# A change to a kernel

A Trainium2 kernel in Tile for eight cores. Each change is traced through the code before it is run; then its result is given, and at the end why.

## The inputs

From the reference program:

~~~python
D_MODEL = 2048
BATCH = 1
SEQ = 256
DEPTH = 1
GRID_W = 64
NA_HEAD_DIM = 64
NA_WIDTH = D_MODEL // 2
NA_HEADS = NA_WIDTH // NA_HEAD_DIM
NA_WIN_ROWS = 8
NA_WIN_COLS = 16
HG_KEY_DIM = 128
HG_VAL_DIM = 128
HG_WIDTH = D_MODEL // 2
HG_HEADS = HG_WIDTH // HG_VAL_DIM
HG_KEY_WIDTH = HG_HEADS * HG_KEY_DIM
HG_CHUNK = 64
N_BRANCHES = 2
NORM_EPS = 1e-6
IN_COLS = 4 * NA_WIDTH + 3 * HG_KEY_WIDTH + 2 * HG_WIDTH + N_BRANCHES * D_MODEL
kernel_name = "hybrid_natten_hgrn2_gated_merge_encoder"
_drawn_inputs = setup_float32
def setup_float32(seed: int = 0) -> dict:
    key = jax.random.key(0)
    ks = jax.random.split(key, 11)
    f32 = jnp.float32
    nrm = lambda k, s: jax.random.normal(k, s, f32)
    x = nrm(ks[0], (BATCH, SEQ, D_MODEL))
    norm_pre_w = 1.0 + 0.02 * nrm(ks[1], (DEPTH, D_MODEL))
    w_in = nrm(ks[2], (DEPTH, D_MODEL, IN_COLS)) * D_MODEL ** -0.5
    b_gate = 0.02 * nrm(ks[3], (DEPTH, N_BRANCHES * D_MODEL))
    na_rel_bias = 0.1 * nrm(ks[4], (DEPTH, NA_HEADS, 2 * NA_WIN_ROWS - 1, 2 * NA_WIN_COLS - 1))
    hg_lb_logits = 0.5 * nrm(ks[5], (DEPTH + 1, 2, HG_KEY_WIDTH))
    hg_norm_w = 1.0 + 0.02 * nrm(ks[6], (DEPTH, HG_WIDTH))
    w_branch = nrm(ks[7], (DEPTH, NA_WIDTH + HG_WIDTH, D_MODEL)) * NA_WIDTH ** -0.5
    w_out = nrm(ks[8], (DEPTH, D_MODEL, D_MODEL)) * D_MODEL ** -0.5
    norm_post_w = 1.0 + 0.02 * nrm(ks[9], (DEPTH, D_MODEL))
    return {"x": x, "norm_pre_w": norm_pre_w, "w_in": w_in, "b_gate": b_gate,
            "na_rel_bias": na_rel_bias, "hg_lb_logits": hg_lb_logits, "hg_norm_w": hg_norm_w,
            "w_branch": w_branch, "w_out": w_out, "norm_post_w": norm_post_w}
def setup_float32(seed=0):
    import zlib
    import numpy as np
    out = dict(_drawn_inputs(seed))
    spreads = {}
    factors = {'b_gate': 8.0, 'na_rel_bias': 12.269, 'hg_norm_w': 11.446, 'norm_post_w': 11.275}
    for name, (base, spread) in spreads.items():
        noise = np.random.default_rng([zlib.crc32(name.encode()), seed]).standard_normal(out[name].shape)
        drawn = base * np.exp(spread * noise) if base else spread * noise
        out[name] = __import__('jax').numpy.asarray(drawn.astype(out[name].dtype))
    for name, factor in factors.items():
        out[name] = (out[name] * factor).astype(out[name].dtype)
    return out
def setup_inputs():
    return {k: jnp.asarray(v).astype(jnp.bfloat16) for k, v in setup_float32(0).items()}
~~~

## The kernel

This version passes the check below.

~~~python
from contextlib import ExitStack
import concourse.bass as bass
import concourse.tile as tile
from concourse import mybir
BF = mybir.dt.bfloat16
F32 = mybir.dt.float32
I8 = mybir.dt.int8
ACT = mybir.ActivationFunctionType
ALU = mybir.AluOpType
AX = mybir.AxisListType
GROUP = [list(range(8))]
ALL8 = ("core_a", "core_b", "hbm")
T = 256
D = 2048
KC = 16
EPS = 1e-6
CLAMP = -40.0
def input_shard_spec():
    return {
        "na_rel_bias": (None, ALL8, None, None),
        "hg_lb_logits": (None, None, ALL8),
        "hg_norm_w": (None, ALL8),
        "w_branch": (None, None, ALL8),
        "w_out": (None, None, ALL8),
        "norm_post_w": (None, ALL8),
    }
def kernel(tc, ins, outs):
    nc = tc.nc
    V, S, G, PE, SP = nc.vector, nc.scalar, nc.gpsimd, nc.tensor, nc.sync
    x, w_in = ins["x"], ins["w_in"]
    out = outs[0]
    PSUM = bass.MemoryType.PSUM
    with tc.tile_pool(name="sb", bufs=1) as sb, tc.tile_pool(name="wk", bufs=2) as wk, tc.tile_pool(
        name="ps", bufs=2, space=PSUM
    ) as ps, tc.tile_pool(name="pg", bufs=2, space=PSUM) as pgp, ExitStack() as sched:
        ptx = ExitStack()
        ptp = ptx.enter_context(tc.tile_pool(name="pt", bufs=1, space=PSUM))
        pools, turns = [ps], [0]
        def bank(dt=F32):
            p = pools[turns[0] // 2 % len(pools)]
            turns[0] += 1
            return p.tile([128, 512 if dt == F32 else 1024], dt, name="bank", tag="bank")
        def gbank():
            return pgp.tile([128, 512], F32, name="gbank", tag="gbank")
        def lbank():
            return plp.tile([128, 512], F32, name="lbank", tag="lbank")
        sched.enter_context(tc.manual_schedule())
        epst = sb.tile([128, 1], F32, name="epst")
        G.memset(epst[:], EPS)
        one1 = sb.tile([128, 1], F32, name="one1")
        G.memset(one1[:], 1.0)
        def rsqrt(dst, src, scale):
            S.activation(out=dst, in_=src, func=ACT.Ln, scale=scale, bias=epst[:, 0:1])
            S.activation(out=dst, in_=dst, func=ACT.Exp, scale=-0.5)
        zz = sb.tile([128, 512], BF, name="zz")
        V.memset(zz[:], 0.0)
        xs = [[sb.tile([128, 1024], BF, name=f"xs{tt}{h}") for h in range(2)] for tt in range(2)]
        vec = sb.tile([KC, 128], BF, name="vec")
        vec2 = sb.tile([9, 128], BF, name="vec2")
        S.dma_start(out=vec[:], in_=ins["norm_pre_w"][0, :].rearrange("(k p) -> k p", p=128))
        for h in range(2):
            for tt in range(2):
                (SP, S)[h].dma_start(out=xs[tt][h][:], in_=x[0, tt * 128 : (tt + 1) * 128, h * 1024 : (h + 1) * 1024])
        S.preload_act_table_set("natural_log_exp_and_others")
        pid = SP.partition_id()
        vpid = V.partition_id()
        def split(name, n):
            return [sb.tile([128, KC // 2, n], BF, name=f"{name}{h}") for h in range(2)]
        def of(t):
            return lambda k: t[k // 8][:, k % 8, :]
        def load_cols(t, base, parts=(0, 1)):
            n = t[0].shape[2]
            for h in parts:
                SP.dma_start(
                    out=t[h][:],
                    in_=w_in[0, h * 1024 : (h + 1) * 1024, bass.ds(pid * n + base, n)].rearrange("(k p) c -> p k c", p=128),
                )
        def load_rows(t, src, k0, n):
            SP.dma_start(out=t[:], in_=ins[src][0, k0 * 128 : (k0 + n) * 128, :].rearrange("(k p) c -> p k c", p=128))
        def load_wb(i, k0, n):
            load_rows(t_wb[i], "w_branch", k0, n)
        def hold(*tiles):
            for t in tiles:
                G.memset(t[:, 0, 0:1], 0.0)
        def load_sec(dst, col, k0=0, n=8):
            SP.dma_start(
                out=dst[:],
                in_=w_in[0, bass.ds((pid % 2) * 1024 + k0 * 128, n * 128), bass.ds((pid // 2) * 1024 + col, 256)].rearrange("(k p) c -> p k c", p=128),
            )
        (t_hz,) = (split(n, 128) for n in ("w_hz",))
        w_hg = [None] * 2 + [sb.tile([128, 8, 256], BF, name=f"w_hg{j}") for j in range(2, 4)]
        w_h3 = [[sb.tile([128, 4, 256], BF, name=f"w_h3{j}{i}") for i in range(2)] for j in range(2)]
        w_na = [sb.tile([128, 8, 256], BF, name=f"w_na{j}") for j in range(4)]
        t_gb = w_hg[2:4]
        t_wo = split("wo", 256)
        t_wb = [sb.tile([128, n, 256], BF, name=f"wb{n}{i}") for i, n in enumerate((4, 4, 8))]
        t_ga = [sb.tile([128, n, 256], BF, name=f"w_ga{n}{i}") for i, n in enumerate((2, 2, 4, 8))]
        w_hz, w_gb, wo = (of(t) for t in (t_hz, t_gb, t_wo))
        w_ga = lambda k: t_ga[k // 2][:, k % 2, :] if k < 4 else t_ga[2][:, k - 4, :] if k < 8 else t_ga[3][:, k - 8, :]
        wb = lambda k: t_wb[k // 4][:, k % 4, :] if k < 8 else t_wb[2][:, k - 8, :]
        def load_ga(i, k0, n):
            SP.dma_start(out=t_ga[i][:], in_=w_in[0, k0 * 128 : (k0 + n) * 128, bass.ds(pid * 256 + 9216, 256)].rearrange("(k p) c -> p k c", p=128))
        load_ga(0, 0, 2)
        load_ga(1, 2, 2)
        load_ga(2, 4, 4)
        for i in range(2):
            load_sec(w_h3[0][i], 4096, 4 * i, 4)
        SP.dma_start(out=vec2[0:4, :], in_=ins["hg_lb_logits"][:, :, :].rearrange("l d p -> (l d) p"))
        SP.dma_start(out=vec2[4:5, :], in_=ins["hg_norm_w"][:, :])
        for b in range(2):
            SP.dma_start(out=vec2[5 + 2 * b : 7 + 2 * b, :], in_=ins["b_gate"][0, bass.ds(pid * 256 + 2048 * b, 256)].rearrange("(c p) -> c p", p=128))
        for i in range(2):
            load_sec(w_h3[1][i], 4096 + 256, 4 * i, 4)
        for j in range(2, 4):
            load_sec(w_hg[j], 4096 + j * 256)
        for j in range(3):
            load_sec(w_na[j], j * 256)
        NBW = 5 * 31 + 64
        nbx = sb.tile([128, 2, NBW], BF, name="nbx")
        nb = sb.tile([128, 2, 6, 64], BF, name="nb")
        for r in range(2):
            SP.dma_start(
                out=nbx[r * 64 : r * 64 + 64, :, :],
                in_=bass.AP(tensor=ins["na_rel_bias"], offset=(5 - r) * 31 - 48, ap=[[1, 64], [465, 2], [1, NBW]]),
            )
        ident = sb.tile([128, 128], BF, name="ident")
        G.memset(ident[:], 1.0)
        G.affine_select(out=ident[:], in_=ident[:], pattern=[[-1, 128]], compare_op=ALU.is_equal, fill=0.0, base=0, channel_multiplier=1)
        scs = sb.tile([128, 8], F32, name="scs")
        G.memset(scs[:], 1.0)
        G.memset(scs[:, 0:2], 0.125)
        scl = sb.tile([128, 1], F32, name="scl")
        V.tensor_copy(scl[:], scs[:, bass.ds(vpid, 1)])
        oEa = [sb.tile([128, 8, 128], BF, name=f"oEa{tt}") for tt in range(2)]
        oEb = [sb.tile([128, 8, 128], BF, name=f"oEb{tt}") for tt in range(2)]
        yE = [[sb.tile([128, 8, 128], BF, name=f"yE{tt}{c}") for c in range(2)] for tt in range(2)]
        zE = [[sb.tile([128, 8, 128], BF, name=f"zE{tt}{n}") for n in range(2)] for tt in range(2)]
        sE = [sb.tile([128, 8, 2], BF, name=f"sE{tt}") for tt in range(2)]
        ra = sb.tile([128, 8, T], BF, name="ra")
        rah = sb.tile([128, 8, T], BF, name="rah")
        bufs = oEa + oEb + yE[0] + yE[1] + zE[0] + zE[1] + sE + [ra, rah]
        cc = sched.enter_context(tc.collective(replica_groups=GROUP, shared_outs=[t[:] for t in bufs], sems=len(bufs)))
        used = []
        def gather(dst, src, **pat):
            sem = cc.sems[len(used)]
            used.append(sem)
            inc = cc.remote_dma_broadcast_einops(dst, src, remote_sem=sem, **(pat or {"repeat": "R p f -> S p R f"}))
            cc.wait_inc(sem, inc, acquire=[dst])
        ones = sb.tile([128, 128], BF, name="ones")
        G.memset(ones[:], 1.0)
        z16 = sb.tile([128, 2, 2, T], BF, name="z16")
        G.memset(z16[:], 0.0)
        lf1 = sb.tile([128, 2, 32], F32, name="lf1")
        lf2 = sb.tile([128, 2, 32], F32, name="lf2")
        G.memset(lf1[:], 0.0)
        G.memset(lf2[:], 0.0)
        qz = sb.tile([128, 2, T], BF, name="qz")
        G.memset(qz[:], 0.0)
        mf = sb.tile([128, 2, 2, 16], I8, name="mf")
        mb = sb.tile([128, 2, 2, 16], I8, name="mb")
        for m_, sgn in ((mf, 1), (mb, -1)):
            G.memset(m_[:], 1)
            for b in range(4):
                blk = m_[32 * b : 32 * b + 32, :, :, :]
                G.affine_select(out=blk, in_=blk, pattern=[[0, 2], [16 * sgn, 2], [sgn, 16]], compare_op=ALU.is_ge, fill=0.0, base=0, channel_multiplier=-sgn)
                if sgn == 1:
                    G.affine_select(out=blk, in_=blk, pattern=[[0, 2], [-16, 2], [0, 16]], compare_op=ALU.is_ge, fill=0.0, base=0, channel_multiplier=1)
                else:
                    G.affine_select(out=blk, in_=blk, pattern=[[0, 2], [16, 2], [0, 16]], compare_op=ALU.is_ge, fill=0.0, base=15, channel_multiplier=-1)
        flip = sb.tile([128, 128], BF, name="flip")
        G.memset(flip[:], 0.0)
        for p0 in (0, 64):
            G.memset(flip[p0 : p0 + 64, p0 : p0 + 64], 1.0)
            G.affine_select(out=flip[p0 : p0 + 64, p0 : p0 + 64], in_=flip[p0 : p0 + 64, p0 : p0 + 64], pattern=[[1, 64]], compare_op=ALU.is_equal, fill=0.0, base=-63, channel_multiplier=1)
        mk = sb.tile([128, 6, 64], BF, name="mk")
        G.memset(mk[:], 0.0)
        for p0 in (0, 64):
            lo, hi = mk[p0 : p0 + 64, :, 0:48], mk[p0 : p0 + 64, :, 16:64]
            G.affine_select(out=lo, in_=lo, pattern=[[0, 6], [1, 48]], compare_op=ALU.is_ge, fill=-1e30, base=-55, channel_multiplier=1)
            G.affine_select(out=hi, in_=hi, pattern=[[0, 6], [-1, 48]], compare_op=ALU.is_ge, fill=-1e30, base=54, channel_multiplier=-1)
        xT = sb.tile([128, KC, T], BF, name="xT")
        ss = sb.tile([128, 2, 4], F32, name="ss")
        rs = sb.tile([128, 2], F32, name="rs")
        vecf = sb.tile([128, KC], F32, name="vecf")
        npwf = vecf
        pwm = bank()
        for _ in range(5):
            PE.matmul(pwm[:], lhsT=zz[:, 0:128], rhs=zz[:], start=True, stop=True)
        V.memset(ss[:], 0.0)
        junk = [sb.tile([128, 1024], BF, name=f"junk{e}") for e in range(2)]
        def sq_s(tt, h, j, c0=0, c1=1024):
            S.activation(out=junk[0][:, c0:c1], in_=xs[tt][h][:, c0:c1], func=ACT.Square, accum_out=ss[:, tt, j : j + 1])
        def sq_v(tt, h, j, c0=0, c1=1024):
            V.scalar_tensor_tensor(out=junk[1][:, c0:c1], in0=xs[tt][h][:, c0:c1], scalar=1.0, in1=xs[tt][h][:, c0:c1], op0=ALU.mult, op1=ALU.mult, accum_out=ss[:, tt, j : j + 1])
        pnw = bank(BF)
        pts = [ptp.tile([128, 4, T], BF, name=f"pt{b}") for b in range(4)]
        def xpose(tt, b):
            for kk in range(4):
                k = b % 2 * 4 + kk
                PE.transpose(pts[b][:, kk, tt * 128 : tt * 128 + 128], xs[tt][b // 2][:, k * 128 : (k + 1) * 128], ident[:])
        def xevac_v(b):
            V.tensor_tensor(out=xT[:, b * 4 : b * 4 + 4, :], in0=pts[b][:], in1=vecf[:, b * 4 : b * 4 + 4].unsqueeze(2).to_broadcast([128, 4, T]), op=ALU.mult)
        def xevac_s(b):
            for kk in range(4):
                k = b * 4 + kk
                S.activation(out=xT[:, k, :], in_=pts[b][:, kk, :], func=ACT.Copy, scale=vecf[:, k : k + 1])
        xTh = sb.tile([128, 8, T], BF, name="xTh")
        def xhalf(b):
            V.tensor_copy(xTh[:, b * 4 : b * 4 + 4, :], xT[:, bass.ds((vpid % 2) * 8 + b * 4, 4), :])
        PE.transpose(pnw[:, 0:KC], vec[:], ident[0:KC, 0:KC])
        V.tensor_copy(vecf[:, 0:KC], pnw[:, 0:KC])
        xpose(0, 0)
        xpose(0, 1)
        for tt, b in ((1, 0), (1, 1), (0, 2), (0, 3), (1, 2), (1, 3)):
            xpose(tt, b)
        dl = sb.tile([128, 2, 2], F32, name="dl")
        sq_s(0, 0, 0)
        sq_v(1, 0, 0, 0, 512)
        sq_s(1, 0, 2, 512, 1024)
        xevac_v(0)
        xevac_s(1)
        xevac_v(2)
        xevac_s(3)
        xhalf(0)
        sq_s(1, 1, 1)
        sq_v(0, 1, 1, 0, 512)
        rrow = sb.tile([128, T], F32, name="rrow")
        def times_rrow(dst, src, n, E=V):
            E.tensor_tensor(out=dst, in0=src, in1=bass.AP(tensor=rrow[:].tensor, offset=rrow[:].offset, ap=[list(rrow[:].ap[0]), [0, n], [1, T]]), op=ALU.mult)
        vecg = sb.tile([128, 9], F32, name="vecg")
        def rrow_mm():
            pr = bank()
            for tt in range(2):
                for e in range(2):
                    PE.matmul(pr[:, tt * 128 : tt * 128 + 128], lhsT=ones[:], rhs=dg[:, tt, e, :], start=(e == 0), stop=(e == 1))
            PE.matmul(pr[:, 256:265], lhsT=vec2[:], rhs=ident[0:9, 0:9], start=True, stop=True)
            S.copy(rrow[:], pr[:, 0:T])
            S.copy(vecg[:], pr[:, 256:265])
        def projT(dst, w, k0=0, k1=KC):
            for k in range(k0, k1):
                PE.matmul(dst, lhsT=w(k), rhs=xT[:, k, :], start=(k == 0), stop=(k == KC - 1))
        def sec_mm(w, rhs, p, dds=(0, 1)):
            for dd in dds:
                for k in range(8):
                    PE.matmul(p[dd], lhsT=w(k)[:, dd * 128 : dd * 128 + 128], rhs=rhs[:, k, :], start=(k == 0), stop=(k == 7))
        def two(split=False):
            p = bank()
            return [p[:, 0:T], bank()[:, 0:T] if split else p[:, T : 2 * T]]
        ph = sb.tile([128, 8, T], BF, name="ph")
        xTn = sb.tile([128, 8, T], BF, name="xTn")
        gt = [[sb.tile([128, T], F32, name=f"gt{b}{c}") for c in range(2)] for b in range(2)]
        def gate_mm(pg, c, wg, h):
            for k in range(4 * h, 4 * h + 4):
                PE.matmul(pg[:, 0:T], lhsT=wg(k)[:, c * 128 : c * 128 + 128], rhs=xT[:, k, :], start=(k == 0), stop=(k == KC - 1))
        def gate_pre(b, c, pg):
            V.tensor_tensor(out=gt[b][c][:], in0=pg[:, 0:T], in1=rrow[:], op=ALU.mult)
        def gate_tanh(b, c):
            S.activation(out=gt[b][c][:], in_=gt[b][c][:], func=ACT.Tanh, scale=0.5, bias=bgf[:, 2 * b + c : 2 * b + c + 1])
        pga = [gbank(), gbank()]
        for q in range(2):
            for c in range(2):
                gate_mm(pga[c], c, w_ga, q)
        bank()
        xhalf(1)
        sq_v(0, 1, 2, 512, 1024)
        V.tensor_reduce(out=rs[:], in_=ss[:], axis=AX.X, op=ALU.add)
        rsqrt(rs[:], rs[:], 1.0 / D)
        dg = sb.tile([128, 2, 2, 128], BF, name="dg")
        S.activation(out=dg[:, 0, 0, :], in_=ident[:], func=ACT.Copy, scale=rs[:, 0:1])
        V.tensor_scalar(out=dg[:, 1, 0, :], in0=ident[:], scalar1=rs[:, 1:2], scalar2=None, op0=ALU.mult)
        for tt in (1, 0):
            V.scalar_tensor_tensor(out=dg[:, tt, 1, :], in0=ident[:], scalar=rs[:, tt : tt + 1], in1=dg[:, tt, 0, :], op0=ALU.mult, op1=ALU.subtract)
        p0 = two(True)
        for k in range(8):
            for dd in range(2):
                PE.matmul(p0[dd], lhsT=w_h3[0][k // 4][:, k % 4, dd * 128 : dd * 128 + 128], rhs=xTh[:, k, :], start=(k == 0), stop=(k == 7))
        ptx.close()
        pools.append(sched.enter_context(tc.tile_pool(name="pm", bufs=2, space=PSUM)))
        turns[0] = 2
        plp = sched.enter_context(tc.tile_pool(name="pl", bufs=2, space=PSUM))
        def evac_h(j, p):
            for dd in range(2):
                times_rrow(ph[:, 2 * j + dd : 2 * j + dd + 1, :], p[dd].unsqueeze(1), 1)
        p1 = two()
        sec_mm(lambda k: w_h3[1][k // 4][:, k % 4, :], xTh, p1, (0,))
        rrow_mm()
        evac_h(0, p0)
        sec_mm(lambda k: w_h3[1][k // 4][:, k % 4, :], xTh, p1, (1,))
        times_rrow(xTn[:, 0:4, :], xTh[:, 0:4, :], 4)
        times_rrow(xTn[:, 4:8, :], xTh[:, 4:8, :], 4, G)
        evac_h(1, p1)
        for j in (2, 3):
            p = two(True)
            sec_mm(lambda k: w_hg[j][:, k, :], xTh, p)
            evac_h(j, p)
        V.tensor_tensor(out=dl[:, 0, :], in0=vecg[:, 2:4], in1=vecg[:, 0:2], op=ALU.subtract)
        V.tensor_tensor(out=dl[:, 1, :], in0=vecg[:, 0:2], in1=vecg[:, 2:4], op=ALU.subtract)
        S.activation(out=dl[:], in_=dl[:], func=ACT.Exp)
        lb2 = sb.tile([128, 2, 2], F32, name="lb2")
        V.tensor_scalar(out=lb2[:], in0=dl[:], scalar1=1.0, scalar2=None, op0=ALU.add)
        V.reciprocal(out=lb2[:], in_=lb2[:])
        lnol = sb.tile([128, 2], F32, name="lnol")
        S.activation(out=lnol[:], in_=lb2[:, 1, :], func=ACT.Ln)
        gather(rah[:], ph[:], rearrange="R p s f -> s p R f")
        hold(w_na[3])
        load_sec(w_na[3], 768)
        load_cols(t_hz, 8192)
        load_ga(3, 8, 8)
        load_wb(0, 0, 4)
        qk = sb.tile([128, 3, T], F32, name="qk")
        ZW = 264
        Z = sb.tile([128, 2, ZW], F32, name="Z")
        V.memset(Z[:, :, 0:1], 0.0)
        zt = Z[:]
        fst = [None, None]
        rahs = rah[:].rearrange("p (s m) t -> p s m t", m=2)
        def forget_a(d):
            fl = wk.tile([128, T], F32, name="fl")
            fst[d] = fl
            V.tensor_tensor(out=fl[:], in0=rahs[:, 1 + d, 0, :], in1=rahs[:, 1 + d, 1, :], op=ALU.add)
            V.tensor_scalar(out=fl[:], in0=fl[:], scalar1=CLAMP, scalar2=None, op0=ALU.max)
        def forget_b():
            es = [[wk.tile([128, T], F32, name=f"e{i}") for i in range(3)] for d in range(2)]
            for d in range(2):
                S.activation(out=es[d][0][:], in_=fst[d][:], func=ACT.Exp, scale=-1.0)
            for d in range(2):
                e, l1, l2 = es[d]
                S.activation(out=l1[:], in_=e[:], func=ACT.Ln, bias=one1[:, 0:1])
                S.activation(out=l2[:], in_=e[:], func=ACT.Ln, scale=lb2[:, 0, d : d + 1], bias=one1[:, 0:1])
                V.tensor_tensor_scan(out=Z[:, d, 1 : 1 + T], data0=l2[:], data1=l1[:], initial=0.0, op0=ALU.add, op1=ALU.subtract)
                G.tensor_tensor(out=fst[d][:], in0=fst[d][:], in1=l1[:], op=ALU.add)
            for d in range(2):
                S.activation(out=qk[:, 2 * d, :], in_=fst[d][:], func=ACT.Exp, scale=-1.0, bias=lnol[:, d : d + 1])
        def zap(off, dims):
            return bass.AP(tensor=zt.tensor, offset=zt.offset + off, ap=[list(zt.ap[0])] + dims)
        def rel(dst, blk, ref):
            n = T // blk
            V.tensor_tensor(
                out=dst.rearrange("p d (n b) -> p d n b", b=blk),
                in0=zap(1, [[ZW - 1, 2], [blk, n], [1, blk]]),
                in1=zap(ref, [[ZW, 2], [blk, n], [0, blk]]),
                op=ALU.subtract)
        lvl, dvs = {}, {}
        def level_a(B):
            level_rel(B)
            level_exp(B)
        def level_rel(B):
            dv = sb.tile([128, 2, T], F32, name=f"dv{B}")
            dvs[B] = dv
            rel(dv[:], 2 * B, B)
        zn = sb.tile([128, 2, 1], F32, name="zn")
        def level_top():
            dv = sb.tile([128, 2, T], F32, name="dv128")
            dvs[128] = dv
            for d in range(2):
                y = 1 - d
                S.activation(out=dv[:, d, 0:128], in_=Z[:, d, y : y + 128], func=ACT.Exp, scale=-1.0, bias=Z[:, d, 128:129])
                S.activation(out=dv[:, d, 128:256], in_=Z[:, d, y + 128 : y + 256], func=ACT.Exp, bias=zn[:, d, :])
        def level_exp(B):
            dvv = dvs[B][:].rearrange("p d (n h b) -> p (d n) h b", h=2, b=B)
            S.activation(out=dvv[:, :, 0, :], in_=dvv[:, :, 0, :], func=ACT.Exp, scale=-1.0)
            S.activation(out=dvv[:, :, 1, :], in_=dvv[:, :, 1, :], func=ACT.Exp, scale=1.0)
        def level_b(B):
            dv5 = dvs[B][:].rearrange("p d (n h b) -> p d n h b", h=2, b=B)
            q5 = qk[:].rearrange("p d (n h b) -> p d n h b", h=2, b=B)
            if B > 16:
                L = sb.tile([128, 2, T], BF, name=f"L{B}")
                L5 = L[:].rearrange("p d (n h b) -> p d n h b", h=2, b=B)
                V.tensor_tensor(out=L5[:, :, :, 0, :], in0=dv5[:, :, :, 0, :], in1=q5[:, 0:2, :, 0, :], op=ALU.mult)
                G.tensor_tensor(out=L5[:, :, :, 1, :], in0=dv5[:, :, :, 1, :], in1=q5[:, 1:3, :, 1, :], op=ALU.mult)
                lvl[B] = L
            else:
                zv = z16[:].rearrange("p d w (n h b) -> p d w n h b", h=2, b=16)
                for d in range(2):
                    V.tensor_tensor(out=zv[:, d, d, :, 0, :], in0=dv5[:, d, :, 0, :], in1=q5[:, d, :, 0, :], op=ALU.mult)
                    G.tensor_tensor(out=zv[:, d, 1 - d, :, 1, :], in0=dv5[:, d, :, 1, :], in1=q5[:, d + 1, :, 1, :], op=ALU.mult)
        def level_mm(B):
            L = lvl[B]
            for n in range(T // (2 * B)):
                lo, mid, hi = n * 2 * B, n * 2 * B + B, (n + 1) * 2 * B
                for d in range(2):
                    s0, s1 = (lo, mid) if d == 0 else (mid, hi)
                    t0, t1 = (mid, hi) if d == 0 else (lo, mid)
                    PE.matmul(ppv[s0 % 128 : s0 % 128 + B, s0 // 128, t0:t1], lhsT=L[:, d, s0:s1], rhs=L[:, d, t0:t1], start=True, stop=True)
        pa = sb.tile([128, 8, T], BF, name="pa")
        def na_mm(j, engines):
            p = two(j == 3)
            sec_mm(lambda k: w_na[j][:, k, :], xTn, p)
            for dd, e in enumerate(engines):
                if e == "s":
                    S.activation(out=pa[:, 2 * j + dd, :], in_=p[dd], func=ACT.Copy, scale=scl[:, 0:1])
                else:
                    V.tensor_scalar(out=pa[:, 2 * j + dd, :], in0=p[dd], scalar1=scl[:, 0:1], scalar2=None, op0=ALU.mult)
        def turn(dst, r4):
            for kt in range(2):
                for m in range(2):
                    PE.matmul(dst[:, kt * 128 : kt * 128 + 128], lhsT=r4[:, m, kt * 128 : kt * 128 + 128], rhs=ident[:], start=(m == 0), stop=(m == 1))
        na_mm(0, "ss")
        for d in range(2):
            forget_a(d)
        na_mm(1, "vv")
        forget_b()
        na_mm(2, "vs")
        for h in range(2):
            G.tensor_tensor(
                out=nb[:, h, :, :], in0=bass.AP(tensor=nbx[:].tensor, offset=nbx[:].offset + h * NBW, ap=[list(nbx[:].ap[0]), [31, 6], [1, 64]]),
                in1=mk[:], op=ALU.add)
        level_rel(64)
        V.tensor_scalar(out=zn[:], in0=Z[:, :, 128:129], scalar1=-1.0, scalar2=None, op0=ALU.mult)
        V.tensor_tensor(out=qk[:, 1, :], in0=rahs[:, 0, 0, :], in1=rahs[:, 0, 1, :], op=ALU.add)
        na_mm(3, "sv")
        level_top()
        level_rel(32)
        gather(ra[:], pa[:], rearrange="R p s f -> s p R f")
        hold(*t_gb)
        load_cols(t_gb, 9216 + 2048)
        load_wb(1, 4, 4)
        load_wb(2, 8, 8)
        wpost = sb.tile([128, 256], BF, name="wpost")
        SP.dma_start(out=wpost[:], in_=bass.AP(tensor=ins["norm_post_w"], offset=0, ap=[[0, 128], [1, 256]]))
        for h in range(2):
            load_rows(t_wo[h], "w_out", 8 * h, 8)
        hv = sb.tile([128, 2, 128], BF, name="hv")
        pv = lbank()
        pp = lbank()
        ppv = pp[:].rearrange("p (a t) -> p a t", t=T)
        za = sb.tile([128, T], F32, name="za")
        zb = sb.tile([128, T], F32, name="zb")
        sga = sb.tile([128, T], F32, name="sga")
        sgb = sb.tile([128, T], F32, name="sgb")
        oTb = sb.tile([128, T], BF, name="oTb")
        ras = ra[:].rearrange("p (s m) t -> p s m t", m=2)
        kT = sb.tile([128, T], BF, name="kT")
        def qadd(h):
            hs = slice(h * 64, h * 64 + 64)
            V.tensor_tensor(out=qz[hs, h, :], in0=ras[hs, 0, 0, :], in1=ras[hs, 0, 1, :], op=ALU.add)
        def sigmoid_clamped(dst, z):
            S.activation(out=dst, in_=z, func=ACT.Exp, scale=-1.0)
            S.activation(out=dst, in_=dst, func=ACT.Ln, bias=one1[:, 0:1])
            S.activation(out=dst, in_=dst, func=ACT.Exp, scale=-1.0)
        pz = bank()
        projT(pz[:, 0:T], w_hz, 0, KC)
        bank()
        turn(pv, rahs[:, 3, :, :])
        gate_mm(pga[0], 0, w_ga, 2)
        level_b(128)
        level_exp(64)
        level_rel(16)
        level_exp(32)
        level_b(64)
        level_exp(16)
        S.copy(hv[:].rearrange("p k d -> p (k d)"), pv[:, 0:T])
        V.tensor_tensor(out=zb[:], in0=pz[:, 0:T], in1=rrow[:], op=ALU.mult)
        V.tensor_scalar(out=zb[:], in0=zb[:], scalar1=CLAMP, scalar2=None, op0=ALU.max)
        sigmoid_clamped(sgb[:], zb[:])
        qadd(0)
        V.tensor_tensor(out=kT[:], in0=ras[:, 1, 0, :], in1=ras[:, 1, 1, :], op=ALU.add)
        qadd(1)
        bgf = sb.tile([128, 4], F32, name="bgf")
        V.tensor_scalar(out=bgf[:], in0=vecg[:, 5:9], scalar1=0.5, scalar2=None, op0=ALU.mult)
        pw = bank()
        turn(pw, ras[:, 2, :, :])
        av = sb.tile([128, 2, 128], BF, name="av")
        S.copy(av[:], pw[:, 0:T].rearrange("p (k d) -> p k d", k=2))
        sps, mxs, pes, sms = [], [], [], []
        for qt in range(2):
            sp = bank()
            spv = sp[:].rearrange("p (h t) -> p h t", t=T)
            sps.append(spv)
            PE.matmul(spv[:, :, :].rearrange("p h (j c) -> p h j c", c=64), lhsT=flip[:], rhs=nb[:, :, 2 - 2 * qt : 6 - 2 * qt, :], start=True, stop=False)
        for qt in range(2):
            for h in range(2):
                PE.matmul(sps[qt][:, h, :], lhsT=qz[:, h, qt * 128 : qt * 128 + 128], rhs=kT[:], start=False, stop=(h == 1))
        dm = sb.tile([128, 2, T], F32, name="dm")
        rel(dm[:], 16, 8)
        V.tensor_scalar(out=dm[:], in0=dm[:], scalar1=-80.0, scalar2=80.0, op0=ALU.max, op1=ALU.min)
        ep = sb.tile([128, 2, T], F32, name="ep")
        en = sb.tile([128, 2, T], F32, name="en")
        S.activation(out=ep[:], in_=dm[:], func=ACT.Exp)
        S.activation(out=en[:], in_=dm[:], func=ACT.Exp, scale=-1.0)
        for qt in range(2):
            spv = sps[qt]
            mx = wk.tile([128, 2], F32, name="mx")
            V.tensor_reduce(out=mx[:], in_=spv, axis=AX.X, op=ALU.max, negate=True)
            mxs.append(mx)
            pe = wk.tile([128, 2, T], BF, name="pe")
            sm = wk.tile([128, 2], F32, name="sm")
            pes.append(pe)
            sms.append(sm)
            for h in range(2):
                S.activation(out=pe[:, h, :], in_=spv[:, h, :], func=ACT.Exp, bias=mx[:, h : h + 1], accum_out=sm[:, h : h + 1])
        G.tensor_tensor(out=za[:], in0=ras[:, 3, 0, :], in1=ras[:, 3, 1, :], op=ALU.add)
        G.tensor_scalar(out=za[:], in0=za[:], scalar1=CLAMP, scalar2=None, op0=ALU.max)
        level_b(32)
        level_b(16)
        lq = sb.tile([128, 2, T], BF, name="lq")
        lk = sb.tile([128, 2, T], BF, name="lk")
        V.tensor_tensor(out=lq[:, 0, :], in0=ep[:, 0, :], in1=qk[:, 1, :], op=ALU.mult)
        G.tensor_tensor(out=lk[:, 1, :], in0=ep[:, 1, :], in1=qk[:, 2, :], op=ALU.mult)
        V.tensor_tensor(out=lk[:, 0, :], in0=en[:, 0, :], in1=qk[:, 0, :], op=ALU.mult)
        G.tensor_tensor(out=lq[:, 1, :], in0=en[:, 1, :], in1=qk[:, 1, :], op=ALU.mult)
        G.tensor_tensor(out=zb[:], in0=zb[:], in1=sgb[:], op=ALU.mult)
        gate_mm(pga[0], 0, w_ga, 3)
        for B in (128, 64):
            level_mm(B)
        for h in (2, 3):
            gate_mm(pga[1], 1, w_ga, h)
        pgb = [bank()]
        gate_mm(pgb[0], 0, w_gb, 0)
        level_mm(32)
        pl = lbank()
        plv = pl[:, 0:128].rearrange("p (v a t) -> p v a t", v=2, a=2)
        for a in range(2):
            for b in range(4):
                c0 = a * 128 + b * 32
                o = slice(b * 32, b * 32 + 32)
                for d in range(2):
                    PE.matmul(ppv[o, a, c0 : c0 + 32], lhsT=z16[:, d, 0, c0 : c0 + 32], rhs=z16[:, d, 1, c0 : c0 + 32], start=(d == 0), stop=(d == 1))
        gate_mm(pgb[0], 0, w_gb, 1)
        for a in range(2):
            for b in range(4):
                c0 = a * 128 + b * 32
                o = slice(b * 32, b * 32 + 32)
                for d in range(2):
                    PE.matmul(plv[o, d, a, :], lhsT=lk[:, d, c0 : c0 + 32], rhs=lq[:, d, c0 : c0 + 32], start=True, stop=True)
        pT = sb.tile([128, 2, T], BF, name="pT")
        for a in range(2):
            S.copy(pT[:, a, :], ppv[:, a, :])
        S.activation(out=sga[:], in_=za[:], func=ACT.Exp, scale=-1.0)
        dqs = [wk.tile([128, 2, 128], BF, name="dq") for qt in range(2)]
        PTs = []
        def over_sum(qt):
            V.reciprocal(out=sms[qt][:], in_=sms[qt][:])
            for h in range(2):
                (V, G)[qt].tensor_scalar(out=dqs[qt][:, h, :], in0=ident[:], scalar1=sms[qt][:, h : h + 1], scalar2=None, op0=ALU.mult)
        pqs = []
        def softmaxT(qt):
            ptb = bank()
            pq_ = ptb[:].rearrange("p (h a t) -> p h a t", h=2, t=128)
            pqs.append(pq_)
            for h in range(2):
                for kt in range(2):
                    PE.matmul(pq_[:, h, kt, :], lhsT=pes[qt][:, h, kt * 128 : kt * 128 + 128], rhs=dqs[qt][:, h, :], start=True, stop=True)
            PTs.append(wk.tile([128, 2, 2, 128], BF, name="PT"))
        def diag(ap, b):
            return bass.AP(tensor=ap.tensor, offset=ap.offset + b * 32, ap=[list(ap.ap[0]), [T + 128, 2], [1, 32]])
        over_sum(0)
        over_sum(1)
        softmaxT(0)
        S.copy(PTs[0][:], pqs[0])
        S.activation(out=sga[:], in_=sga[:], func=ACT.Ln, bias=one1[:, 0:1])
        V.copy_predicated(lf1[:].rearrange("p a t -> p (a t)"), mf[:].rearrange("p a h t -> p (a h t)"), plv[:, 0, :, :].rearrange("p a t -> p (a t)"))
        V.copy_predicated(lf2[:].rearrange("p a t -> p (a t)"), mb[:].rearrange("p a h t -> p (a h t)"), plv[:, 1, :, :].rearrange("p a t -> p (a t)"))
        V.tensor_tensor(out=lf1[:], in0=lf1[:], in1=lf2[:], op=ALU.add)
        for b in range(4):
            o = slice(b * 32, b * 32 + 32)
            V.tensor_tensor(out=diag(pT[o, :, :], b), in0=diag(ppv[o, :, :], b), in1=lf1[o, :, :], op=ALU.add)
        for h in (2, 3):
            gate_mm(pgb[0], 0, w_gb, h)
        po = bank()
        for st in range(2):
            PE.matmul(po[:, 0:T], lhsT=hv[:, st, :], rhs=pT[:, st, :], start=(st == 0), stop=(st == 1))
        osq = sb.tile([128, T], BF, name="osq")
        S.activation(out=sga[:], in_=sga[:], func=ACT.Exp, scale=-1.0)
        S.activation(out=osq[:], in_=po[:, 0:T], func=ACT.Square)
        G.tensor_tensor(out=za[:], in0=za[:], in1=sga[:], op=ALU.mult)
        gate_pre(0, 0, pga[0])
        gate_pre(1, 0, pgb[0])
        softmaxT(1)
        oTa = [sb.tile([128, 128], BF, name=f"oTa{tt}") for tt in range(2)]
        def na_mms(tt, poa):
            for h in range(2):
                hs = slice(h * 64, h * 64 + 64)
                for kt in range(2):
                    PE.matmul(poa[hs, :], lhsT=av[:, kt, hs], rhs=PTs[tt][:, h, kt, :], start=(kt == 0), stop=(kt == 1))
        def na_out(tt, poa):
            ts = slice(tt * 128, tt * 128 + 128)
            V.tensor_tensor(out=oTa[tt][:], in0=poa, in1=za[:, ts], op=ALU.mult)
            gather(oEa[tt][:], oTa[tt][:])
        def hg_out(tt):
            ts = slice(tt * 128, tt * 128 + 128)
            V.tensor_tensor(out=oTb[:, ts], in0=ob[:, ts], in1=rb[:, ts], op=ALU.mult)
            gather(oEb[tt][:], oTb[:, ts])
        pn = po[:, 256:512]
        na_mms(0, pl[:, 128:256])
        PE.matmul(pn, lhsT=ones[:], rhs=osq[:], start=True, stop=True)
        rb = sb.tile([128, T], F32, name="rb")
        S.copy(PTs[1][:], pqs[1])
        rsqrt(rb[:], pn, 1.0 / 128)
        S.preload_act_table_set("exp_and_others")
        pgb.append(gbank())
        for h in range(3):
            gate_mm(pgb[1], 1, w_gb, h)
        na_out(0, pl[:, 128:256])
        ob = sb.tile([128, T], F32, name="ob")
        V.scalar_tensor_tensor(out=ob[:], in0=po[:, 0:T], scalar=vecg[:, 4:5], in1=zb[:], op0=ALU.mult, op1=ALU.mult)
        hg_out(0)
        na_mms(1, pl[:, 384:512])
        gate_mm(pgb[1], 1, w_gb, 3)
        na_out(1, pl[:, 384:512])
        hg_out(1)
        G.tensor_scalar(out=wpost[:], in0=wpost[:], scalar1=0.5, scalar2=None, op0=ALU.mult)
        gate_pre(0, 1, pga[1])
        gate_pre(1, 1, pgb[1])
        for c in range(2):
            for b in range(2):
                gate_tanh(b, c)
        S.preload_act_table_set("natural_log_exp_and_others")
        yT = [[sb.tile([128, 128], BF, name=f"yT{tt}{c}") for c in range(2)] for tt in range(2)]
        def y_mm(tt, c, b):
            py = bank()[:, 0:128]
            for r in range(8):
                PE.matmul(py, lhsT=wb(b * 8 + r)[:, c * 128 : c * 128 + 128], rhs=(oEa, oEb)[b][tt][:, r, :], start=(r == 0), stop=(r == 7))
            yg = wk.tile([128, 128], F32, name=f"yg{b}")
            V.scalar_tensor_tensor(out=yg[:], in0=gt[b][c][:, tt * 128 : tt * 128 + 128], scalar=1.0, in1=py, op0=ALU.add, op1=ALU.mult)
            return yg
        for tt in range(2):
            for c in range(2):
                yg = [y_mm(tt, c, b) for b in range(2)]
                V.tensor_tensor(out=yT[tt][c][:], in0=yg[0][:], in1=yg[1][:], op=ALU.add)
                gather(yE[tt][c][:], yT[tt][c][:])
        px = [[gbank(), gbank()], [lbank(), lbank()]]
        def px_mm(tt, parts=(0, 1)):
            for i in parts:
                n = 256 if tt and i else 512
                PE.matmul(px[tt][i][:, 0:n], lhsT=ident[:], rhs=xs[tt][1][:, i * 512 : i * 512 + n], start=True, stop=False)
            if tt:
                PE.matmul(pxb[:, 0:256], lhsT=ident[:], rhs=xs[tt][1][:, 768:1024], start=True, stop=False)
        px_mm(0, (1,))
        sst = [wk.tile([128, 1], F32, name="sst") for tt in range(2)]
        def total(tt):
            V.tensor_reduce(out=sst[tt][:], in_=sE[tt][:, :, :], axis=AX.XY, op=ALU.add)
        def rstd(tt):
            rsqrt(sst[tt][:], sst[tt][:], 0.25 / D)
        fs = [sb.tile([128, 8, 256], BF, name=f"f{tt}") for tt in range(2)]
        def fv(tt, i):
            return fs[tt][:, 2 * i : 2 * i + 2, :].rearrange("p r c -> p (r c)")
        def put(tt, i):
            SP.dma_start(out=out[0, tt * 128 : (tt + 1) * 128, i * 512 : i * 512 + 512], in_=fv(tt, i))
        dz = [wk.tile([128, 128], BF, name="dz") for tt in range(2)]
        def spread(tt):
            S.activation(out=dz[tt][:], in_=ident[:], func=ACT.Copy, scale=sst[tt][:, 0:1])
        def scaled(Es, tt, i, w=1):
            for n, E in enumerate(Es):
                cs = slice(n * 128, n * 128 + 128)
                dst, src = fs[tt][:, 2 * i : 2 * i + 2 * w, cs], zE[tt][n][:, 2 * i : 2 * i + 2 * w, :]
                if E is S:
                    S.activation(out=dst, in_=src, func=ACT.Copy, scale=sst[tt][:, 0:1])
                else:
                    E.tensor_scalar(out=dst, in0=src, scalar1=sst[tt][:, 0:1], scalar2=None, op0=ALU.mult)
        def scaled_px(tt):
            for p, r, nr in ((px[tt][0], 4, 2), (px[tt][1], 6, 1), (pxb, 7, 1)) if tt else ((px[tt][1], 6, 2), (px[tt][0], 4, 2)):
                pxv = p[:, 0 : nr * 256].rearrange("p (r n c) -> p r n c", r=nr, n=2)
                for n in range(2):
                    PE.matmul(pxv[:, :, n, :], lhsT=dz[tt][:], rhs=zE[tt][n][:, r : r + nr, :], start=False, stop=(n == 1))
        def addx(E, tt, i):
            E.tensor_tensor(out=fv(tt, i), in0=fv(tt, i), in1=xs[tt][0][:, i * 512 : i * 512 + 512], op=ALU.add)
        for tt in range(2):
            szb = wk.tile([128, 2], BF, name="szb")
            zm = [wk.tile([128, 128], BF, name=f"zm{n}") for n in range(2)]
            for n in range(2):
                pzz = bank()
                for c in range(2):
                    for r in range(8):
                        PE.matmul(pzz[:, 0:128], lhsT=yE[tt][c][:, r, :], rhs=wo(2 * r + c)[:, n * 128 : n * 128 + 128], start=(c == 0 and r == 0), stop=(c == 1 and r == 7))
                junk2 = wk.tile([128, 128], BF, name="junk2")
                if tt == 1 and n == 0:
                    total(0)
                    rstd(0)
                if n == 0:
                    V.tensor_tensor(out=zm[n][:], in0=pzz[:, 0:128], in1=wpost[:, n * 128 : n * 128 + 128], op=ALU.mult)
                    gather(zE[tt][0][:], zm[0][:])
                elif tt == 1:
                    spread(0)
                    scaled((V, V), 0, 0, 2)
                with nc.allow_low_precision(reason="each of the 16 partial sums is rounded once"):
                    S.activation(out=junk2[:], in_=pzz[:, 0:128], func=ACT.Square, accum_out=szb[:, n : n + 1])
                if n == 1:
                    gather(sE[tt][:], szb[:])
                    V.tensor_tensor(out=zm[n][:], in0=pzz[:, 0:128], in1=wpost[:, n * 128 : n * 128 + 128], op=ALU.mult)
                    gather(zE[tt][1][:], zm[1][:])
        px_mm(0, (0,))
        pxb = bank()
        pw2 = bank()
        def warm(n):
            for _ in range(n):
                PE.matmul(pw2[:], lhsT=zz[:, 0:128], rhs=zz[:], start=True, stop=True)
        scaled_px(0)
        px_mm(1)
        addx(V, 0, 0)
        put(0, 0)
        addx(G, 0, 1)
        S.copy(fv(0, 3), px[0][1][:])
        put(0, 3)
        total(1)
        rstd(1)
        V.tensor_copy(fv(0, 2), px[0][0][:])
        put(0, 1)
        put(0, 2)
        warm(3)
        spread(1)
        scaled_px(1)
        scaled((V, V), 1, 0)
        scaled((G, S), 1, 1)
        for i in range(2):
            addx(V, 1, i)
            put(1, i)
        S.copy(fv(1, 2), px[1][0][:])
        put(1, 2)
        V.tensor_copy(fs[1][:, 6, :], px[1][1][:, 0:256])
        S.copy(fs[1][:, 7, :], pxb[:, 0:256])
        put(1, 3)
~~~

## The check

Each version is built for the chip and then run in the instruction-level simulator with its race detector on. The run must end, and the outputs must be finite and agree with the reference within bounds. A version can fail by a data race, a semaphore race, a deadlock, NaN or inf, wrong values, a read of memory that it has not written, or a refusal by the build. The simulator fills memory that was never written with NaN and refuses most reads of bytes that still belong to an earlier tile. Tile gives a tile its slot at its first write; tiles of one tag take their slots in the order in which the code first writes them, while other ready work may be reordered; a deadlock over slots is found when the kernel is built.

## Change 1, to the kernel above

~~~diff
--- before.py
+++ after.py
@@ -150,8 +150,8 @@
         G.memset(ones[:], 1.0)
         z16 = sb.tile([128, 2, 2, T], BF, name="z16")
         G.memset(z16[:], 0.0)
-        lf1 = sb.tile([128, 2, 32], F32, name="lf1")
-        lf2 = sb.tile([128, 2, 32], F32, name="lf2")
+        lf1 = sb.tile([128, 2, 32], BF, name="lf1")
+        lf2 = sb.tile([128, 2, 32], BF, name="lf2")
         G.memset(lf1[:], 0.0)
         G.memset(lf2[:], 0.0)
         qz = sb.tile([128, 2, T], BF, name="qz")
@@ -230,7 +230,7 @@
         vecg = sb.tile([128, 9], F32, name="vecg")
         def rrow_mm():
             pr = bank()
-            for tt in range(2):
+            for tt in (1, 0):
                 for e in range(2):
                     PE.matmul(pr[:, tt * 128 : tt * 128 + 128], lhsT=ones[:], rhs=dg[:, tt, e, :], start=(e == 0), stop=(e == 1))
             PE.matmul(pr[:, 256:265], lhsT=vec2[:], rhs=ident[0:9, 0:9], start=True, stop=True)
@@ -542,8 +542,6 @@
                 for kt in range(2):
                     PE.matmul(pq_[:, h, kt, :], lhsT=pes[qt][:, h, kt * 128 : kt * 128 + 128], rhs=dqs[qt][:, h, :], start=True, stop=True)
             PTs.append(wk.tile([128, 2, 2, 128], BF, name="PT"))
-        def diag(ap, b):
-            return bass.AP(tensor=ap.tensor, offset=ap.offset + b * 32, ap=[list(ap.ap[0]), [T + 128, 2], [1, 32]])
         over_sum(0)
         over_sum(1)
         softmaxT(0)
@@ -551,15 +549,16 @@
         S.activation(out=sga[:], in_=sga[:], func=ACT.Ln, bias=one1[:, 0:1])
         V.copy_predicated(lf1[:].rearrange("p a t -> p (a t)"), mf[:].rearrange("p a h t -> p (a h t)"), plv[:, 0, :, :].rearrange("p a t -> p (a t)"))
         V.copy_predicated(lf2[:].rearrange("p a t -> p (a t)"), mb[:].rearrange("p a h t -> p (a h t)"), plv[:, 1, :, :].rearrange("p a t -> p (a t)"))
-        V.tensor_tensor(out=lf1[:], in0=lf1[:], in1=lf2[:], op=ALU.add)
-        for b in range(4):
-            o = slice(b * 32, b * 32 + 32)
-            V.tensor_tensor(out=diag(pT[o, :, :], b), in0=diag(ppv[o, :, :], b), in1=lf1[o, :, :], op=ALU.add)
         for h in (2, 3):
             gate_mm(pgb[0], 0, w_gb, h)
         po = bank()
         for st in range(2):
-            PE.matmul(po[:, 0:T], lhsT=hv[:, st, :], rhs=pT[:, st, :], start=(st == 0), stop=(st == 1))
+            PE.matmul(po[:, 0:T], lhsT=hv[:, st, :], rhs=pT[:, st, :], start=(st == 0), stop=False)
+        for a in range(2):
+            for b in range(4):
+                o = slice(b * 32, b * 32 + 32)
+                for lf in (lf1, lf2):
+                    PE.matmul(po[:, a * 128 + b * 32 : a * 128 + b * 32 + 32], lhsT=hv[o, a, :], rhs=lf[o, a, :], start=False, stop=(a == 1 and b == 3 and lf is lf2))
         osq = sb.tile([128, T], BF, name="osq")
         S.activation(out=sga[:], in_=sga[:], func=ACT.Exp, scale=-1.0)
         S.activation(out=osq[:], in_=po[:, 0:T], func=ACT.Square)
~~~

### Trace

1. The diff, in order.
 - `lf1`, `lf2`: `[128, 2, 32]`, dtype F32 to BF, in pool `sb`, still memset by `G`.
 - `rrow_mm`: the `tt` loop runs (1, 0); it touches PSUM tile `pr`, columns 128-255 then 0-127.
 - `diag` is removed.
 - The `lf1 + lf2` add and the four `diag` adds, from `ppv` into `pT`, are removed.
 - The two `hv`/`pT` matmuls into `po[:, 0:T]` now end with `stop=False`.
 - Sixteen matmuls are added: `lhsT=hv[o, a, :]`, `rhs=lf[o, a, :]`, output `po[:, a * 128 + b * 32 : ... + 32]`, all `start=False`, with `stop` on the last.

2. Dtype of `lf1`/`lf2`. Who writes them first? `G.memset(lf1[:], 0.0)` and the same for `lf2`, across all 128 partitions and all 64 elements; then `V.copy_predicated` fills the selected places from `plv`. The source is fp32 PSUM and the mask is int8, while the destination is now bf16 in SBUF. The Trainium skill puts the 4-byte restriction on writes to PSUM, and this write goes to SBUF. Its VectorE pages describe conversion through fp32, though they do not describe this instruction's dtype pairing specifically, so some build risk is left. Each instruction has one PSUM tensor input. Range: bf16 has the exponent range of fp32, so a selected finite value rounds at about 2^-9. The old code also rounded the sum into `pT`, which is BF. No new wrong value arises here.

3. Order in `rrow_mm`. Trip `tt=1`: e=0 starts on `pr[:, 128:256]`, e=1 adds. Trip `tt=0`: the start clears the bits of the whole bank, but columns 128-255 already hold both terms and get no further add. Then `pr[:, 256:265]` starts and stops by itself. All four `dg` blocks are written before use: `dg[:, 0, 0, :]` by `S`, `dg[:, 1, 0, :]` by `V`, and the two e=1 blocks by `V` in order (1, 0). The new loop matches that order. Closed.

4. Does the algebra survive removal of the adds? Formerly, on partitions `o` and half a, columns `a*128 + b*32 .. +31` of `pT[:, a, :]` were replaced by `ppv + lf1 + lf2`; the `T + 128` step in `diag` gives a=1 the offset 384 + 32b, meaning `pT[:, 1, 128 + 32b]`. Now `S.copy(pT[:, a, :], ppv[:, a, :])` leaves plain `ppv` there, and the added matmuls contribute `hv[o, a, :].T @ lf[o, a, :]` to `po[:, a*128 + 32b .. +31]`.
 - First: a=0, b=0 gives partitions 0-31, columns 0-31.
 - Middle: a=0, b=3 gives partitions 96-127, columns 96-127.
 - Last: a=1, b=3 gives partitions 96-127, columns 224-255.
 Both `lf` tiles are applied, so the sum is the same. `ppv` at the diagonal was written by the `z16` matmuls before the copy. Values agree if the adds land intact.

5. Accumulate bits. `st=0` has `start=True` on columns 0-255 of the `po` bank and sets the bits; `st=1` and the sixteen additions have `start=False`, hence add. No matmul with `start=True` goes into that bank until `pn = po[:, 256:512]`, whose input `osq` depends on reading the finished `po[:, 0:T]`. The last `stop` is on the matmul that writes columns 224-255; the Trainium skill's PSUM page says `last_mm` has no observable effect on hardware. Closed.

6. Operand legality. K=32 at start partitions 0, 32, 64, 96 with M=128 and N=32. Both operands start at the same partition and both are bf16. The Trainium skill's TensorE page lists those four starts as legal row positions. So each added matmul is a row tile: b=0 at (0, 0), b=1 at (32, 0), b=2 at (64, 0), b=3 at (96, 0).

7. Neighbours on TensorE. Is queue order enough between these writes to one bank? Issue order around the first change of tile:
 - a=0, b=0, `lf1`: rows 0-31, `po` columns 0-31, partitions 0-127.
 - a=0, b=0, `lf2`: same row tile, same columns.
 - a=0, b=1, `lf1`: rows 32-63, `po` columns 32-63, partitions 0-127.
 The step from b=0 to b=1 uses disjoint row groups. The TensorE page says that matmuls on distinct row groups run concurrently, with starts about 4 ns apart. Their outputs share one 2 KiB bank and all four quadrants. The Trainium skill's PSUM page says different row tiles cannot access the same bank at the same time, that software must synchronise them, and that such a pair was measured to raise `PSUM_COLLISION` at 4 or more fp32 columns; here there are 32. Disjoint columns do not help, because the collision is by bank and quadrant.

8. Does something order the pair? Both instructions are on `PE`, and Tile gives two TensorE instructions in one bank only queue order; its own account excepts row tiles and asks for one PSUM tile per row tile. The code has one `po` for all four. Between b=0 and b=1 no instruction from another engine intervenes, and the inputs `lf1`, `lf2` are ready after the two `V` copies and `hv` after the earlier `S.copy`, so no data wait separates them either. Tile changes occur at b=0→1, 1→2, 2→3, again at a=0,b=3 → a=1,b=0, and three more times at a=1: seven unsynchronised pairs.

9. Does the earlier code contain such a pair, so that the check tolerates it? `level_mm`, the `z16` and `plv` groups and `na_mms` slice output partitions but keep all 128 contraction rows: these are column tiles. In `rrow_mm`, `vec2[:]` has K=9 at row 0, following K=128 matmuls that occupy row group 0 too, so no disjoint row groups meet. In `po` itself, the `st=1` matmul uses all rows and conflicts with b=0's row group. The change introduces the first disjoint row tiles into one bank.

10. Remaining places. `V` no longer reads `ppv` after the copy into `pT`, and `pT` is no longer rewritten, so `PE` reads it after `S.copy` only. `osq`, `ob` read `po` after the last added matmul by Tile's tracked dependency. No semaphore, pool tag or bank turn changes. `diag` has no other caller.

11. Weighing. The arithmetic, accumulate bits, initialisation and reorder hold. The bf16 predicated copy is a small build risk. The row-tile writes into the single `po` bank are unordered on every schedule, seven times over, and meet the measured collision condition; the forecast is a PSUM bank conflict reported as a data race.

Verdict before the run: it fails with a data race (chance of passing: 24 in 100).

### Result

The version failed with a data race.

~~~text
concourse.bass_interp.WorkerRaceCondition: Worker process crashed during simulation: 1 (exit code 1), 2 (exit code 1), 3 (exit code 1), 4 (exit code 1), 5 (exit code 1), 6 (exit code 1), 7 (exit code 1), 8 (exit code 1)
Worker 1 raised bass_rust.PsumBankConflict: PSUM bank conflict (core 0): PE WRITE(bank_809) and the earlier PE WRITE(bank_809) both use PSUM bank 0, partitions 0-31, and nothing orders them: the earlier instruction is PE instruction #606 and engine PE is only synchronized with PE instructions through #574. PSUM collision: two Tensor Engine matmuls from different row tiles (stationary operands at SBUF partitions 0 and 32, tiling mode 32x128) write the same PSUM bank quadrant (partitions 0-127 and 0-127) without ordering. The PE array runs different row tiles of one tiling mode concurrently; on  [cut]
Prior Instruction I-813 :  PE Matmult wait:S[DVE_88]>=67 out=[dt.float32@bank_809_set:[[512, 128], [1, 32]]] in=[dt.bfloat16@lf2_206_set:[[64, 32], [1, 32]], dt.bfloat16@hv_601_set:[[256, 32], [1, 128]]] start_tensor_calc=False stop_tensor_calc=False tile_size=(32, 128) tile_position=(0, 0) ldweights=False  layer=timed_kernel
Current Instruction I-814 :  PE Matmult out=[dt.float32@bank_809_set+32:[[512, 128], [1, 32]]] in=[dt.bfloat16@lf1_205_set+2048:[[64, 32], [1, 32]], dt.bfloat16@hv_601_set+8192:[[256, 32], [1, 128]]] start_tensor_calc=False stop_tensor_calc=False tile_size=(32, 128) tile_position=(32, 0) ldweights=False  layer=timed_kernel
Prior Instruction Traceback:
File "kernel.py", line 561, in kernel
PE.matmul(po[:, a * 128 + b * 32 : a * 128 + b * 32 + 32], lhsT=hv[o, a, :], rhs=lf[o, a, :], start=False, stop=(a == 1 and b == 3 and lf is lf2))
~~~

## Why change 1 failed

Another version passed the same check. Against the failing version (the hunks that bear on the fault; 2 others are left out):

~~~diff
--- before.py
+++ after.py
@@ -150,23 +150,15 @@
         G.memset(ones[:], 1.0)
         z16 = sb.tile([128, 2, 2, T], BF, name="z16")
         G.memset(z16[:], 0.0)
-        lf1 = sb.tile([128, 2, 32], BF, name="lf1")
-        lf2 = sb.tile([128, 2, 32], BF, name="lf2")
-        G.memset(lf1[:], 0.0)
-        G.memset(lf2[:], 0.0)
+        lf = sb.tile([128, 2, 2, 128], BF, name="lf")
+        G.memset(lf[:], 0.0)
         qz = sb.tile([128, 2, T], BF, name="qz")
         G.memset(qz[:], 0.0)
-        mf = sb.tile([128, 2, 2, 16], I8, name="mf")
-        mb = sb.tile([128, 2, 2, 16], I8, name="mb")
-        for m_, sgn in ((mf, 1), (mb, -1)):
-            G.memset(m_[:], 1)
-            for b in range(4):
-                blk = m_[32 * b : 32 * b + 32, :, :, :]
-                G.affine_select(out=blk, in_=blk, pattern=[[0, 2], [16 * sgn, 2], [sgn, 16]], compare_op=ALU.is_ge, fill=0.0, base=0, channel_multiplier=-sgn)
-                if sgn == 1:
-                    G.affine_select(out=blk, in_=blk, pattern=[[0, 2], [-16, 2], [0, 16]], compare_op=ALU.is_ge, fill=0.0, base=0, channel_multiplier=1)
-                else:
-                    G.affine_select(out=blk, in_=blk, pattern=[[0, 2], [16, 2], [0, 16]], compare_op=ALU.is_ge, fill=0.0, base=15, channel_multiplier=-1)
+        msk = [sb.tile([128, 2, 8, 16], I8, name=f"m{d}") for d in range(2)]
+        for d, sgn in ((0, 1), (1, -1)):
+            G.memset(msk[d][:], 1)
+            G.affine_select(out=msk[d][:], in_=msk[d][:], pattern=[[0, 2], [16 * sgn, 8], [sgn, 16]], compare_op=ALU.is_ge, fill=0.0, base=0, channel_multiplier=-sgn)
+            G.affine_select(out=msk[d][:], in_=msk[d][:], pattern=[[0, 2], [-16 * sgn, 8], [0, 16]], compare_op=ALU.is_ge, fill=0.0, base=0 if sgn == 1 else 15, channel_multiplier=sgn)
         flip = sb.tile([128, 128], BF, name="flip")
         G.memset(flip[:], 0.0)
         for p0 in (0, 64):
@@ -509,7 +501,7 @@
         gate_mm(pgb[0], 0, w_gb, 0)
         level_mm(32)
         pl = lbank()
-        plv = pl[:, 0:128].rearrange("p (v a t) -> p v a t", v=2, a=2)
+        plv = pl[:].rearrange("p (v a t) -> p v a t", v=2, a=2)
         for a in range(2):
             for b in range(4):
                 c0 = a * 128 + b * 32
@@ -517,12 +509,10 @@
                 for d in range(2):
                     PE.matmul(ppv[o, a, c0 : c0 + 32], lhsT=z16[:, d, 0, c0 : c0 + 32], rhs=z16[:, d, 1, c0 : c0 + 32], start=(d == 0), stop=(d == 1))
         gate_mm(pgb[0], 0, w_gb, 1)
-        for a in range(2):
-            for b in range(4):
-                c0 = a * 128 + b * 32
-                o = slice(b * 32, b * 32 + 32)
-                for d in range(2):
-                    PE.matmul(plv[o, d, a, :], lhsT=lk[:, d, c0 : c0 + 32], rhs=lq[:, d, c0 : c0 + 32], start=True, stop=True)
+        for d in range(2):
+            for a in range(2):
+                c = slice(a * 128, a * 128 + 128)
+                PE.matmul(plv[:, d, a, :], lhsT=lk[:, d, c], rhs=lq[:, d, c], start=True, stop=True)
         pT = sb.tile([128, 2, T], BF, name="pT")
         for a in range(2):
             S.copy(pT[:, a, :], ppv[:, a, :])
@@ -547,18 +537,16 @@
         softmaxT(0)
         S.copy(PTs[0][:], pqs[0])
         S.activation(out=sga[:], in_=sga[:], func=ACT.Ln, bias=one1[:, 0:1])
-        V.copy_predicated(lf1[:].rearrange("p a t -> p (a t)"), mf[:].rearrange("p a h t -> p (a h t)"), plv[:, 0, :, :].rearrange("p a t -> p (a t)"))
-        V.copy_predicated(lf2[:].rearrange("p a t -> p (a t)"), mb[:].rearrange("p a h t -> p (a h t)"), plv[:, 1, :, :].rearrange("p a t -> p (a t)"))
+        for d in range(2):
+            V.copy_predicated(lf[:, d, :, :].rearrange("p a t -> p (a t)"), msk[d][:].rearrange("p a g u -> p (a g u)"), plv[:, d, :, :].rearrange("p a t -> p (a t)"))
         for h in (2, 3):
             gate_mm(pgb[0], 0, w_gb, h)
         po = bank()
         for st in range(2):
             PE.matmul(po[:, 0:T], lhsT=hv[:, st, :], rhs=pT[:, st, :], start=(st == 0), stop=False)
-        for a in range(2):
-            for b in range(4):
-                o = slice(b * 32, b * 32 + 32)
-                for lf in (lf1, lf2):
-                    PE.matmul(po[:, a * 128 + b * 32 : a * 128 + b * 32 + 32], lhsT=hv[o, a, :], rhs=lf[o, a, :], start=False, stop=(a == 1 and b == 3 and lf is lf2))
+        for d in range(2):
+            for a in range(2):
+                PE.matmul(po[:, a * 128 : a * 128 + 128], lhsT=hv[:, a, :], rhs=lf[:, d, a, :], start=False, stop=(d == 1 and a == 1))
         osq = sb.tile([128, T], BF, name="osq")
         S.activation(out=sga[:], in_=sga[:], func=ACT.Exp, scale=-1.0)
         S.activation(out=osq[:], in_=po[:, 0:T], func=ACT.Square)
~~~

The fault is in the added matmuls, `PE.matmul(po[:, a * 128 + b * 32 : ...], lhsT=hv[o, a, :], rhs=lf[o, a, :], start=False, ...)`. With `o = slice(b * 32, b * 32 + 32)` each contracts over 32 rows, so b selects row tile 0, 32, 64 or 96, while every output covers 128 partitions of the one bank of `po`.

The message names the first pair. I-813 (a=0, b=0, `lf2`) is at `tile_position=(0, 0)`; I-814 (a=0, b=1, `lf1`) is at `(32, 0)` and writes 32 columns further on. Both use `tile_size=(32, 128)`, and I-814 carries no wait. The rule is in the Trainium skill's PSUM page and in the message: different row tiles of one tiling mode may not write one bank quadrant unordered. Queue order on `PE` does not order them, and disjoint columns do not help.

The repair widens `lf` to 128 columns per half, zero outside the 16-wide diagonal blocks by memset and mask, and issues four matmuls with `lhsT=hv[:, a, :]`, K=128. No separate row tiles remain, so it is a cure. The wider `plv` supplies the full blocks.

The fault is real on a chip too: the PSUM page measured error 1004 for such writes at 4 or more fp32 columns, and these have 32.

The trace in hindsight. Steps 7 and 8 decided it: step 7 found the exact b=0 to b=1 pair that the message names, `lf2` then `lf1`, and step 8 found that queue order alone stands between them. The recount of step 8 holds: 3 + 1 + 3 = 7 changes of row tile. Step 9 correctly separated the column tiles of the passing kernel from these row tiles. The doubt of step 2 over a predicated copy from fp32 PSUM into bf16 is settled for build and simulator: the failing version got as far as these matmuls, and the passing version still copies into a BF `lf`. No second fault was named. The other six changes of row tile are not run.

To carry over. When a matmul's contraction is cut to 32-partition slices, check whether successive slices at different start partitions write the same PSUM bank and quadrants: on one TensorE queue, disjoint columns and issue order do not make that safe.
